# A change to a kernel

A Trainium2 kernel in raw Bass. Each change is traced through the code before it is run; then its result is given, and at the end why.

## The inputs

From the reference program:

~~~python
D_MODEL = 1024
BATCH = 1
SEQ = 512
DEPTH = 2
N_MIXERS = 2
N_HEADS = 16
HEAD_DIM = D_MODEL // N_HEADS
ATTN_WIDTH = N_HEADS * HEAD_DIM
Q_BLOCK = 128
POOL_WINDOWS = (2, 4, 8, 16)
N_POOL_GROUPS = len(POOL_WINDOWS)
POOL_GROUP_DIM = D_MODEL // N_POOL_GROUPS
D_FF = ((8 * D_MODEL // 3 + 255) // 256) * 256
N_ATTN_LAYERS = (DEPTH + 1) // 2
N_POOL_LAYERS = DEPTH // 2
EPS = 1e-6
kernel_name = "stickbreak_pool_interleaved_trunk"
_drawn_inputs = setup_inputs
def setup_inputs(seed: int = 0) -> dict:
    key = jax.random.key(seed)
    ks = jax.random.split(key, 12)
    f32 = jnp.float32
    x = jax.random.normal(ks[0], (BATCH, SEQ, D_MODEL), f32)
    mix_norm = 1.0 + 0.02 * jax.random.normal(ks[1], (DEPTH, D_MODEL), f32)
    ffn_norm = 1.0 + 0.02 * jax.random.normal(ks[2], (DEPTH, D_MODEL), f32)
    attn_w_qkv = jax.random.normal(ks[3], (N_ATTN_LAYERS, D_MODEL, 3 * ATTN_WIDTH), f32) * D_MODEL ** -0.5
    attn_q_norm = 1.0 + 0.02 * jax.random.normal(ks[4], (N_ATTN_LAYERS, HEAD_DIM), f32)
    attn_k_norm = 1.0 + 0.02 * jax.random.normal(ks[5], (N_ATTN_LAYERS, HEAD_DIM), f32)
    attn_w_o = jax.random.normal(ks[6], (N_ATTN_LAYERS, ATTN_WIDTH, D_MODEL), f32) * ATTN_WIDTH ** -0.5
    pool_w = jax.random.normal(ks[7], (N_POOL_LAYERS, N_POOL_GROUPS, POOL_GROUP_DIM, POOL_GROUP_DIM), f32) * POOL_GROUP_DIM ** -0.5
    pool_scale = 1.0 + 0.02 * jax.random.normal(ks[8], (N_POOL_LAYERS, D_MODEL), f32)
    ffn_w_gu = jax.random.normal(ks[9], (DEPTH, D_MODEL, 2 * D_FF), f32) * D_MODEL ** -0.5
    ffn_w_down = jax.random.normal(ks[10], (DEPTH, D_FF, D_MODEL), f32) * D_FF ** -0.5
    return {"x": x, "mix_norm": mix_norm, "ffn_norm": ffn_norm,
            "attn_w_qkv": attn_w_qkv, "attn_q_norm": attn_q_norm, "attn_k_norm": attn_k_norm,
            "attn_w_o": attn_w_o, "pool_w": pool_w, "pool_scale": pool_scale,
            "ffn_w_gu": ffn_w_gu, "ffn_w_down": ffn_w_down}
def setup_inputs(seed=0):
    import zlib
    import numpy as np
    out = dict(_drawn_inputs(seed))
    spreads = {}
    factors = {'mix_norm': 2.856,
     'ffn_norm': 3.239,
     'attn_q_norm': 8.0,
     'attn_k_norm': 8.0,
     'pool_scale': 5.133}
    for name, (base, spread) in spreads.items():
        noise = np.random.default_rng([zlib.crc32(name.encode()), seed]).standard_normal(out[name].shape)
        drawn = base * np.exp(spread * noise) if base else spread * noise
        out[name] = __import__('jax').numpy.asarray(drawn.astype(out[name].dtype))
    for name, factor in factors.items():
        out[name] = (out[name] * factor).astype(out[name].dtype)
    return out
~~~

## The kernel

This version passes the check below. Parts that the changes do not touch are left out, as marked.

~~~python
from contextlib import ExitStack
import numpy as np
import concourse.bass as bass
from concourse import mybir
F32, F32R, BF16, I32 = mybir.dt.float32, mybir.dt.float32r, mybir.dt.bfloat16, mybir.dt.int32
ALU, ACT = mybir.AluOpType, mybir.ActivationFunctionType
P = 128
D, SEQ, HEADS, HD = 1024, 512, 16, 64
DFF = 2816
EPS = 1e-6
KT = D // P
FT = DFF // P
QB = SEQ // P
PAIRS = HEADS // 2
WINDOWS = (2, 4, 8, 16)
GW = D // len(WINDOWS)
REACH = P + max(WINDOWS)
UK = 8
DOWN_UNITS = ((0, 8), (8, 16), (16, FT))
MASKED = -1e30
ZOFF = (0, 512, 1024, 896)
ZW = tuple(SEQ - P * i for i in range(QB))
ZCOLS = sum(ZW)
USE_WO = PAIRS
USE_GU = (USE_WO + 3, USE_WO + 3 + FT + KT + 1)
USE_DOWN = (USE_GU[0] + FT, USE_GU[1] + FT)
USE_POOL = (USE_DOWN[0] + KT - 1, USE_DOWN[0] + KT)
USE_DOWN2 = (PAIRS + 2, PAIRS + 2 + KT)
USE_LAST_DOWN = (USE_DOWN[0] + KT, USE_DOWN[0] + KT - 1, USE_DOWN2[0] + KT - 1)
RES_WO, RES_DOWN, RES_POOL = 0, (KT, 3 * KT), 2 * KT
SPLIT_FFN, SPLIT_POOL = (KT, 3 * KT), 2 * KT
SUMS, SQUARES = (0, KT + 1, 2 * KT + 1), (0, KT)
V_MIX, V_FFN, V_SCALE, V_Q, V_K = 0, 2 * KT, 4 * KT, 5 * KT, 5 * KT + 1
def build(nc, x_in, vec_in, table_in, wqkv, wo, wgu, wdown, wpool, out):
    ctx = ExitStack()
    def sb(name, shape, dt=F32, where=ctx):
        return where.enter_context(nc.sbuf_tensor(name, shape, dt))
    def sem(name):
        return ctx.enter_context(nc.semaphore(name))
    with ctx:
        X = sb("X", [P, KT, SEQ])
        HH = sb("HH", [P, KT, SEQ], F32R)
        HL = sb("HL", [P, KT, SEQ], F32R)
        RAW = [sb(f"RAW{s}", [P, UK * P]) for s in range(3)]
        WH = [sb(f"WH{s}", [P, UK * P], F32R) for s in range(3)]
        WL = [sb(f"WL{s}", [P, UK * P], F32R) for s in range(3)]
        R = sb("R", [P, SEQ])
        SQ = sb("SQ", [P, SEQ])
        SQSUM = sb("SQSUM", [P, SEQ])
        VEC = sb("VEC", [P, 5 * KT + 2])
        RT = sb("RT", [P, QB, 1])
        EPSC = sb("EPSC", [P, 1])
        ONES = sb("ONES", [P, P])
        PAIRONESF = sb("PAIRONESF", [P, P])
        PAIRONES = sb("PAIRONES", [P, P], F32R)
        IDENT = sb("IDENT", [P, P])
        IDENTB = sb("IDENTB", [P, P], BF16)
        MASKB = sb("MASKB", [P, P], BF16)
        TRIF = sb("TRIF", [P, P])
        NEGTRI = sb("NEGTRI", [P, P], F32R)
        NEGBELOW = sb("NEGBELOW", [P, P], F32R)
        NEGONES = sb("NEGONES", [P, P], F32R)
        with ExitStack() as start:
            XSQ = sb("XSQ", [P, KT, SEQ], where=start)
        with ExitStack() as attn:
            OH = sb("OH", [P, PAIRS, SEQ], F32R, attn)
            OL = sb("OL", [P, PAIRS, SEQ], F32R, attn)
            QKF = [sb(f"{n}F", [P, SEQ], where=attn) for n in "QK"]
            QKH = [sb(f"{n}H", [P, SEQ], F32R, attn) for n in "QK"]
            QKL = [sb(f"{n}L", [P, SEQ], F32R, attn) for n in "QK"]
            VT = sb("VT", [P, SEQ], where=attn)
            VH = sb("VH", [P, QB, 4, HD], F32R, attn)
            VL = sb("VL", [P, QB, 4, HD], F32R, attn)
            RS = sb("RS", [P, SEQ], where=attn)
            SQH = sb("SQH", [P, SEQ], F32R, attn)
            SQL = sb("SQL", [P, SEQ], F32R, attn)
            E = [sb(f"E{h}", [P, ZCOLS], where=attn) for h in range(2)]
            SP = [sb(f"SP{h}", [P, ZCOLS], where=attn) for h in range(2)]
            AH = [sb(f"AH{h}", [P, ZCOLS], F32R, attn) for h in range(2)]
            AL = [sb(f"AL{h}", [P, ZCOLS], F32R, attn) for h in range(2)]
        FIRST_SQ = [(SQ[:], SQH[:], SQL[:]), (E[0][:, 0:SEQ], AH[0][:, 0:SEQ], AL[0][:, 0:SEQ])]
        FIRST_RS = [RS[:], E[1][:, 0:SEQ]]
        with ExitStack() as ffn:
            FH = sb("FH", [P, FT, SEQ], F32R, ffn)
            FL = sb("FL", [P, FT, SEQ], F32R, ffn)
            G = sb("G", [P, SEQ], where=ffn)
            S = sb("S", [P, SEQ], where=ffn)
            U = sb("U", [P, SEQ], where=ffn)
            A = sb("A", [P, SEQ], where=ffn)
        Y = [G, S]
        with ExitStack() as pool_mix:
            sb("FH_FIRST", [P, 2 * KT, SEQ], F32R, pool_mix)
            BAND = sb("BAND", [P, len(WINDOWS), QB, REACH], where=pool_mix)
# ... lines 94 to 97 left out
            TABLE = sb("TABLE", [P, len(WINDOWS), 2, REACH], where=pool_mix)
        UH = FH[:, KT:2 * KT, :].rearrange("p (g x) s -> p g (x s)", x=2)
        UL = FL[:, KT:2 * KT, :].rearrange("p (g x) s -> p g (x s)", x=2)
        def bands(tiles):
            flat = tiles.rearrange("p f s -> p (f s)")[:, 0:len(WINDOWS) * QB * REACH]
            return flat.rearrange("p (g b c) -> p g b c", g=len(WINDOWS), b=QB)
        BANDH, BANDL = bands(FH[:, 0:5, :]), bands(FL[:, 0:5, :])
        PS = ctx.enter_context(nc.psum_tensor("PS", [P, 8 * 512], F32))
        def bank(b, n=1):
            return PS[:, b * 512:(b + n) * 512]
        def ref_order(row):
            return row.rearrange("p (r b) -> p b r", b=QB)
        def by_block(row):
            return row.rearrange("p (b r) -> p b r", b=QB)
        Z = [bank(0, 3)[:, 0:ZCOLS], bank(3, 3)[:, 0:ZCOLS]]
        PROJ, MISC = bank(6), bank(7)
        RES = [bank(6), bank(7)]
        WO_OUT = [bank(6), bank(7), bank(1)]
        LAST_O = bank(0)
        TOK = [bank(0, 2), bank(2, 2), bank(4, 2), bank(0, 2)]
        POOLED = [bank(b) for b in (6, 7, 2, 3, 4, 5, 6, 7)]
        GATE, UP = bank(0), bank(1)
        FIRST_SUMS = (bank(1), bank(2))
        x_loaded = [sem(f"x_loaded{i}") for i in range(4)]
        vec_loaded, table_loaded = sem("vec_loaded"), sem("table_loaded")
        raw_full = [sem(f"raw_full{s}") for s in range(3)]
        hi_ready = [sem(f"hi_ready{s}") for s in range(3)]
        lo_ready = [sem(f"lo_ready{s}") for s in range(3)]
        unit_done = [sem(f"unit_done{s}") for s in range(3)]
        stored = [sem(f"stored{i}") for i in range(2)]
        made, const_ready, tri_ready, vzero = sem("made"), sem("const_ready"), sem("tri_ready"), sem("vzero")
        eps_ready, gain_ready, ones_ready = sem("eps_ready"), sem("gain_ready"), sem("ones_ready")
        xsq_done, xsq_even, stats_done, ln_done, r_ready = sem("xsq_done"), sem("xsq_even"), sem("stats_done"), sem("ln_done"), sem("r_ready")
        hh_done, hl_done, xsum_done = sem("hh_done"), sem("hl_done"), sem("xsum_done")
        sq_one, sqsum_done = sem("sq_one"), sem("sqsum_done")
        resid_done = sem("resid_done")
        qksq_done, qksh_done, qksl_done, norm_done = sem("qksq_done"), sem("qksh_done"), sem("qksl_done"), sem("norm_done")
        rs_done, qkn_done, qkh_done, qkl_done = sem("rs_done"), sem("qkn_done"), sem("qkh_done"), sem("qkl_done")
        proj_read, misc_read = sem("proj_read"), sem("misc_read")
        vt_done, vh_done = sem("vt_done"), sem("vh_done")
        z_done, abs_done, exp_done, l_done = sem("z_done"), sem("abs_done"), sem("exp_done"), sem("l_done")
        sum2_done, sum1_done = sem("sum2_done"), sem("sum1_done")
        sp_done, sph_done, spl_done, tail_done = sem("sp_done"), sem("sph_done"), sem("spl_done"), sem("tail_done")
        prob_done, ph_done, pl_done = sem("prob_done"), sem("ph_done"), sem("pl_done")
        o_done, oh_done = sem("o_done"), sem("oh_done")
        g_done, s_done, u_done, a_done = sem("g_done"), sem("s_done"), sem("u_done"), sem("a_done")
        fh_done, fl_done = sem("fh_done"), sem("fl_done")
        tok_done, uh_done, ul_done, last_sq = sem("tok_done"), sem("uh_done"), sem("ul_done"), sem("last_sq")
        band_done, bandh_done, bandl_done = sem("band_done"), sem("bandh_done"), sem("bandl_done")
        pool_done = sem("pool_done")
        block = ctx.enter_context(nc.Block())
        @block.sync
        def _(sp):
            def load(slot, use, src, tiles=UK):
                if not (isinstance(use, int) and use == 0):
                    sp.wait_ge(lo_ready[slot], use)
                sp.dma_start(RAW[slot][:, 0:tiles * P], src).then_inc(raw_full[slot], 16)
            sp.dma_start(VEC[:], vec_in).then_inc(vec_loaded, 16)
            for i in range(4):
                sp.dma_start(X[:, 2 * i:2 * i + 2, :], x_in[:, 2 * i:2 * i + 2, :]).then_inc(x_loaded[i], 16)
# ... lines 158 to 170 left out
                def down(c, order=(0, 1, 2)):
                    for j in order:
                        k0, k1 = DOWN_UNITS[j]
                        use = c + (USE_DOWN2[layer] if j == 2 else USE_DOWN[layer])
                        if layer == 0 and isinstance(c, int):
                            use = USE_LAST_DOWN[j]
                        load(j, use, wdown[layer, c, :, k0 * P:k1 * P], k1 - k0)
# ... lines 178 to 188 left out
        def _(pool):
            nc.gpsimd.memset(IDENT[:], 0.0).then_inc(made, 1)
            nc.gpsimd.memset(IDENTB[:], 0.0).then_inc(made, 1)
            nc.gpsimd.memset(MASKB[:], MASKED).then_inc(made, 1)
            nc.gpsimd.memset(TRIF[:], -1.0).then_inc(made, 1)
            nc.gpsimd.memset(PAIRONESF[:], 0.0).then_inc(made, 1)
            pool.wait_ge(made, 5)
            for t in (IDENT, IDENTB):
                nc.gpsimd.affine_select(out=t[:], in_=t[:], compare_op=ALU.not_equal, fill=1.0, base=0,
                                        pattern=[[-1, P]], channel_multiplier=1).then_inc(const_ready, 1)
            nc.gpsimd.affine_select(out=MASKB[:], in_=MASKB[:], compare_op=ALU.is_ge, fill=0.0, base=0,
                                    pattern=[[-1, P]], channel_multiplier=1).then_inc(const_ready, 1)
            nc.gpsimd.affine_select(out=TRIF[:], in_=TRIF[:], compare_op=ALU.is_ge, fill=0.0, base=0,
                                    pattern=[[-1, P]], channel_multiplier=1).then_inc(const_ready, 1)
            for h in range(2):
                pool.wait_ge(const_ready, 4 + h)
                nc.gpsimd.memset(PAIRONESF[h * HD:(h + 1) * HD, h * HD:(h + 1) * HD], 1.0).then_inc(const_ready, 1)
            for k in range(0, KT, 2):
                pool.wait_ge(const_ready, 6)
                pool.wait_ge(x_loaded[k // 2], 16)
                nc.gpsimd.tensor_tensor(XSQ[:, k, :], X[:, k, :], X[:, k, :], ALU.mult).then_inc(xsq_even, 1)
                if k:
                    pool.wait_ge(xsq_even, k)
                    nc.gpsimd.tensor_tensor(XSQ[:, 0, :], XSQ[:, 0, :], XSQ[:, k, :], ALU.add).then_inc(xsq_even, 1)
            nc.gpsimd.memset(VH[:].bitcast(F32), 0.0).then_inc(vzero, 1)
            nc.gpsimd.memset(VL[:].bitcast(F32), 0.0).then_inc(vzero, 1)
            def qk_square(n, j):
                if j == 0:
                    pool.wait_ge(proj_read, 3 * n + 1)
                else:
                    pool.wait_ge(misc_read, 4 * n)
                pool.wait_ge(qksl_done, 2 * n + j)
                nc.gpsimd.tensor_tensor(SQ[:], QKF[j][:], QKF[j][:], ALU.mult).then_inc(qksq_done, 1)
                pool.wait_ge(norm_done, 2 * n + j)
                pool.wait_ge(qksq_done, 2 * n + (j + 1))
                nc.gpsimd.tensor_tensor(SQH[:], QKF[j][:], QKF[j][:], ALU.mult).then_inc(qksh_done, 1)
                pool.wait_ge(qksh_done, 2 * n + (j + 1))
                nc.gpsimd.tensor_tensor(SQL[:], SQ[:], SQH[:].bitcast(F32), ALU.subtract).then_inc(qksl_done, 1)
            def qk_lo(n, j):
                pool.wait_ge(qkh_done, 2 * n + (j + 1))
                nc.gpsimd.tensor_tensor(QKL[j][:], QKF[j][:], QKH[j][:].bitcast(F32), ALU.subtract)\
                    .then_inc(qkl_done, 1)
            def weights_lo(use):
                for slot in (1, 2):
                    pool.wait_ge(hi_ready[slot], use + 1)
                    nc.gpsimd.tensor_tensor(WL[slot][:], RAW[slot][:], WH[slot][:].bitcast(F32), ALU.subtract)\
                        .then_inc(lo_ready[slot], 1)
            with pool.Fori(1, PAIRS) as n:
                weights_lo(n)
                qk_square(n, 0)
                qk_square(n, 1)
                qk_lo(n, 0)
                qk_lo(n, 1)
            weights_lo(USE_WO)
            def square_sum(round_, first, tiles):
                pool.wait_ge(stats_done, round_ + 1)
                if round_ == 0:
                    pool.wait_ge(qksl_done, 2 * PAIRS)
                nc.gpsimd.memset(SQSUM[:], 0.0).then_inc(sqsum_done, 1)
                with pool.Fori(0, tiles) as c:
                    pool.wait_ge(sqsum_done, c + (SUMS[round_] + 1))
                    pool.wait_ge(resid_done, c + (first + 1))
                    pool.wait_ge(vec_loaded, 16)
                    nc.gpsimd.tensor_tensor(SQ[:], X[:, c, :], X[:, c, :], ALU.mult).then_inc(sq_one, 1)
                    pool.wait_ge(sq_one, c + (SQUARES[round_] + 1))
                    nc.gpsimd.tensor_tensor(SQSUM[:], SQSUM[:], SQ[:], ALU.add).then_inc(sqsum_done, 1)
            def ffn_mul(layer):
                with pool.Fori(0, FT) as f:
                    pool.wait_ge(s_done, f + (FT * layer + 1))
                    pool.wait_ge(u_done, f + (FT * layer + 1))
                    nc.gpsimd.tensor_tensor(A[:], U[:], S[:], ALU.mult).then_inc(a_done, 1)
            square_sum(0, RES_WO, KT)
            ffn_mul(0)
# ... lines 262 to 280 left out
        def _(act):
            def hi(slot, use):
                act.wait_ge(raw_full[slot], 16 * use + 16)
                if not (isinstance(use, int) and use == 0):
                    act.wait_ge(unit_done[slot], use)
                nc.scalar.activation(WH[slot][:], RAW[slot][:], ACT.Copy).then_inc(hi_ready[slot], 1)
            def inverse_rms(src, n, round_, to=R[:]):
                act.wait_ge(stats_done, round_ + 1)
                nc.scalar.activation(to, src, ACT.Ln, bias=EPSC[:], scale=1.0 / n).then_inc(ln_done, 1)
                act.wait_ge(ln_done, round_ + 1)
                nc.scalar.activation(to, to, ACT.Exp, scale=-0.5).then_inc(r_ready, 1)
            nc.scalar.preload_act_table_set("natural_log_exp_and_others")
            act.wait_ge(eps_ready, 1)
            def start_square(k):
                nc.scalar.activation(XSQ[:, k, :], X[:, k, :], ACT.Square).then_inc(xsq_done, 1)
            act.wait_ge(vec_loaded, 16)
            for i in range(KT // 2):
                act.wait_ge(x_loaded[i], 16)
# ... lines 299 to 301 left out
                if i == 0:
                    hi(0, 0)
                elif i < KT // 2 - 1:
                    start_square(2 * i - 1)
            hi(1, 0)
            start_square(KT - 3)
            start_square(KT - 1)
            act.wait_ge(const_ready, 6)
            nc.scalar.activation(NEGTRI[:], TRIF[:], ACT.Copy).then_inc(tri_ready, 1)
            nc.scalar.activation(PAIRONES[:], PAIRONESF[:], ACT.Copy).then_inc(tri_ready, 1)
            hi(2, 0)
            inverse_rms(bank(0), D, 0)
            def qk_rms(n, j, sums=(PROJ, MISC), rs=RS[:]):
                act.wait_ge(norm_done, 2 * n + (j + 1))
                if not isinstance(n, int):
                    act.wait_ge(qkn_done, 2 * n + j)
                if j == 0:
                    nc.scalar.activation(rs, sums[0], ACT.Ln, bias=EPSC[:], scale=1.0 / HD).then_inc(proj_read, 1)
                    act.wait_ge(proj_read, 3 * n + 2)
                else:
                    nc.scalar.activation(rs, sums[1], ACT.Ln, bias=EPSC[:], scale=1.0 / HD).then_inc(misc_read, 1)
                    act.wait_ge(misc_read, 2 if isinstance(n, int) else 4 * n + 1)
                nc.scalar.activation(rs, rs, ACT.Exp, scale=-0.5).then_inc(rs_done, 1)
            def qk_hi(n, j):
                act.wait_ge(qkn_done, 2 * n + (j + 1))
                nc.scalar.activation(QKH[j][:], QKF[j][:], ACT.Copy).then_inc(qkh_done, 1)
            for j in range(2):
                act.wait_ge((proj_read, misc_read)[j], 1)
                nc.scalar.activation(FIRST_SQ[j][0], QKF[j][:], ACT.Square).then_inc(qksq_done, 1)
                nc.scalar.activation(FIRST_SQ[j][1], QKF[j][:], ACT.Square).then_inc(qksh_done, 1)
            for j in range(2):
                qk_rms(0, j, FIRST_SUMS, FIRST_RS[j])
            for j in range(2):
                qk_hi(0, j)
            hi(0, 1)
            def score_exp(a, h):
                act.wait_ge(abs_done, 2 * a + (h + 1))
                nc.scalar.activation(E[h][:], E[h][:], ACT.Exp, scale=-1.0).then_inc(exp_done, 1)
            def score_ln(a, h):
                act.wait_ge(exp_done, 2 * a + (h + 1))
                nc.scalar.activation(E[h][:], E[h][:], ACT.Ln, bias=1.0).then_inc(l_done, 1)
            def v_hi(a):
                act.wait_ge(vt_done, a + 1)
                nc.scalar.activation(VH[:, :, 0:4:3, :], MISC.rearrange("p (b h d) -> p b h d", b=QB, h=2),
                                     ACT.Copy).then_inc(vh_done, 1)
            def probs(a, h):
                act.wait_ge(tail_done, 2 * a + (h + 1))
                nc.scalar.activation(E[h][:], Z[h], ACT.Exp).then_inc(prob_done, 1)
            def o_hi(a, src=MISC):
                act.wait_ge(o_done, a + 1)
                act.wait_ge(vec_loaded, 16)
                nc.scalar.activation(ref_order(OH[:, a, :]), by_block(src), ACT.Copy).then_inc(oh_done, 1)
            with act.Fori(0, PAIRS - 1) as a:
                n = a + 1
                hi(1, n)
                hi(2, n)
                score_exp(a, 0)
                v_hi(a)
                score_ln(a, 0)
                score_exp(a, 1)
                score_ln(a, 1)
                hi(0, n + 1)
                probs(a, 0)
                qk_rms(n, 0)
                qk_hi(n, 0)
                probs(a, 1)
                qk_rms(n, 1)
                qk_hi(n, 1)
                o_hi(a)
            a = PAIRS - 1
            hi(1, USE_WO)
            hi(2, USE_WO)
            score_exp(a, 0)
            v_hi(a)
            score_ln(a, 0)
            score_exp(a, 1)
            score_ln(a, 1)
            probs(a, 0)
            probs(a, 1)
            o_hi(a, LAST_O)
            def next_hi(c, first, gains):
                act.wait_ge(resid_done, c + (first + 1))
                act.wait_ge(vec_loaded, 16)
                nc.scalar.activation(HH[:, c, :], X[:, c, :], ACT.Copy, scale=VEC[:, bass.ds(gains + c, 1)])\
                    .then_inc(hh_done, 1)
            for c in range(KT):
                if c + 3 < KT:
                    hi(c % 3, USE_WO + c // 3 + 1)
                elif c % 3 == 0:
                    hi(0, USE_GU[0])
                next_hi(c, RES_WO, V_FFN)
            def f_hi(layer, f):
                act.wait_ge(a_done, f + (FT * layer + 1))
                act.wait_ge(vec_loaded, 16)
                nc.scalar.activation(FH[:, f, :], A[:], ACT.Copy).then_inc(fh_done, 1)
            def gate_up(layer, f):
                hi(1, f + USE_GU[layer])
                if not (isinstance(f, int) and f == 0):
                    f_hi(layer, f - 1)
                if isinstance(f, int):
                    inverse_rms(MISC, D, layer * 2 + 1)
                act.wait_ge(g_done, f + (FT * layer + 1))
                nc.scalar.activation(S[:], G[:], ACT.Silu).then_inc(s_done, 1)
                hi(0, f + (USE_GU[layer] + 1))
            def ffn(layer):
# ... lines 407 to 409 left out
                f_hi(layer, FT - 1)
                def down(c, last=False):
                    hi(1, c + USE_DOWN[layer])
                    hi(2, c + USE_DOWN2[layer])
                    if not last:
                        hi(0, c + (USE_DOWN[layer] + 1))
                def store(c, j):
                    act.wait_ge(resid_done, c + (RES_DOWN[1] + 1))
                    act.dma_start(out[:, c, :], Y[j][:]).then_inc(stored[j], 16)
# ... lines 419 to 442 left out
            def token_hi(g):
                if g % 2:
                    act.wait_ge(unit_done[g // 2], USE_POOL[g // 2] + 1)
                else:
                    act.wait_ge(tok_done, g // 2 + 1)
                act.wait_ge(unit_done[1], USE_LAST_DOWN[1] + 1)
                nc.scalar.activation(UH[:, g, :], TOK[g], ACT.Copy).then_inc(uh_done, 1)
            def band_hi(g):
                act.wait_ge(band_done, 2 * g + 2)
                act.wait_ge(unit_done[0], USE_LAST_DOWN[0] + 1)
                nc.scalar.activation(BANDH[:, g], BAND[:, g], ACT.Copy).then_inc(bandh_done, 1)
            def pool_square(c):
                if c >= QB:
                    act.wait_ge(sqsum_done, SUMS[2] + c - QB + (c == QB))
                nc.scalar.activation(XSQ2[:, c % QB, :], X[:, c, :], ACT.Square).then_inc(xsq_done, 1)
# ... lines 458 to 477 left out
        def _(dve):
            def lo(slot, use):
                dve.wait_ge(hi_ready[slot], use + 1)
                nc.vector.tensor_tensor(WL[slot][:], RAW[slot][:], WH[slot][:].bitcast(F32), ALU.subtract)\
                    .then_inc(lo_ready[slot], 1)
            nc.vector.memset(EPSC[:], EPS).then_inc(eps_ready, 1)
            nc.vector.memset(ONES[:], 1.0).then_inc(ones_ready, 1)
            nc.vector.memset(NEGONES[:].bitcast(F32), -1.0).then_inc(tri_ready, 1)
            dve.wait_ge(vec_loaded, 16)
            def add_square(k):
                if k == KT:
                    dve.wait_ge(xsq_even, KT - 1)
                else:
                    dve.wait_ge(xsq_done, (k + 1) // 2)
                if k > 3:
                    dve.wait_ge(xsum_done, k // 2 - 1)
                nc.vector.tensor_tensor(SQSUM[:], XSQ[:, 1, :] if k == 3 else SQSUM[:], XSQ[:, k % KT, :], ALU.add)\
                    .then_inc(xsum_done, 1)
            nc.vector.tensor_scalar(VEC[:, V_Q:V_Q + 1], VEC[:, V_Q:V_Q + 1], HD ** -0.5, None, ALU.mult)\
                .then_inc(gain_ready, 1)
            for k in range(KT):
                dve.wait_ge(hh_done, k + 1)
                nc.vector.scalar_tensor_tensor(HL[:, k, :], X[:, k, :], VEC[:, V_MIX + k:V_MIX + k + 1],
                                               HH[:, k, :].bitcast(F32), ALU.mult, ALU.subtract).then_inc(hl_done, 1)
                if k == 1:
                    lo(0, 0)
                if k == 5:
                    add_square(3)
            lo(1, 0)
            dve.wait_ge(const_ready, 6)
            nc.vector.tensor_scalar(NEGBELOW[:], TRIF[:], -1.0, -1.0, ALU.mult, ALU.add).then_inc(tri_ready, 1)
            add_square(5)
            add_square(7)
            add_square(KT)
            lo(2, 0)
            def scale_qk(n, j):
                dve.wait_ge(unit_done[j], n + 1)
                if isinstance(n, int):
                    dve.wait_ge(r_ready, 1)
                else:
                    dve.wait_ge(qkl_done, 2 * n + (j - 1))
                nc.vector.tensor_tensor(QKF[j][:], (PROJ, MISC)[j], R[:], ALU.mult)\
                    .then_inc((proj_read, misc_read)[j], 1)
            def scale_v(n):
                dve.wait_ge(unit_done[2], n + 1)
                nc.vector.tensor_tensor(VT[:], PROJ, R[:], ALU.mult).then_inc(proj_read, 1)
            def qk_norm(n, j, rs=RS[:]):
                dve.wait_ge(rs_done, 2 * n + (j + 1))
                dve.wait_ge(gain_ready, 1)
                nc.vector.scalar_tensor_tensor(QKF[j][:], QKF[j][:], VEC[:, V_Q + j:V_Q + j + 1], rs,
                                               ALU.mult, ALU.mult).then_inc(qkn_done, 1)
            def first_lo(j):
                whole, hi_, lo_ = FIRST_SQ[j]
                dve.wait_ge(qksh_done, j + 1)
                nc.vector.tensor_tensor(lo_, whole, hi_.bitcast(F32), ALU.subtract).then_inc(qksl_done, 1)
            def first_qk_lo(j):
                dve.wait_ge(qkh_done, j + 1)
                nc.vector.tensor_tensor(QKL[j][:], QKF[j][:], QKH[j][:].bitcast(F32), ALU.subtract)\
                    .then_inc(qkl_done, 1)
            scale_qk(0, 0)
            first_lo(0)
            scale_qk(0, 1)
            first_lo(1)
            qk_norm(0, 0, FIRST_RS[0])
            qk_norm(0, 1, FIRST_RS[1])
            first_qk_lo(0)
            first_qk_lo(1)
            scale_v(0)
            lo(0, 1)
            def score_abs(a, h):
                dve.wait_ge(z_done, 2 * a + (h + 1))
                nc.vector.tensor_scalar(E[h][:].bitcast(I32), Z[h].bitcast(I32), 0x7FFFFFFF, None, ALU.bitwise_and)\
                    .then_inc(abs_done, 1)
            def softplus(a, h):
                dve.wait_ge(l_done, 2 * a + (h + 1))
                nc.vector.scalar_tensor_tensor(SP[h][:], Z[h], 0.0, E[h][:], ALU.max, ALU.add).then_inc(sp_done, 1)
                for i, done in ((2, sp_done), (1, sum2_done)):
                    own = SP[h][:, ZOFF[i] + P:ZOFF[i] + ZW[i]]
                    dve.wait_ge(done, 2 * a + (h + 1))
                    nc.vector.tensor_tensor(own, own, SP[h][:, ZOFF[i + 1]:ZOFF[i + 1] + ZW[i + 1]], ALU.add)\
                        .then_inc(sum2_done if i == 2 else sum1_done, 1)
                dve.wait_ge(sum1_done, 2 * a + (h + 1))
                nc.vector.tensor_copy(AH[h][:], SP[h][:]).then_inc(sph_done, 1)
                dve.wait_ge(sph_done, 2 * a + (h + 1))
                nc.vector.tensor_tensor(AL[h][:], SP[h][:], AH[h][:].bitcast(F32), ALU.subtract).then_inc(spl_done, 1)
            def v_lo(a):
                dve.wait_ge(vh_done, a + 1)
                nc.vector.tensor_tensor(VL[:, :, 0:4:3, :], MISC.rearrange("p (b h d) -> p b h d", b=QB, h=2),
                                        VH[:, :, 0:4:3, :].bitcast(F32), ALU.subtract).then_inc(misc_read, 1)
            def probs_split(a, h):
                dve.wait_ge(prob_done, 2 * a + (h + 1))
                nc.vector.tensor_copy(AH[h][:], E[h][:]).then_inc(ph_done, 1)
                dve.wait_ge(ph_done, 2 * a + (h + 1))
                nc.vector.tensor_tensor(AL[h][:], E[h][:], AH[h][:].bitcast(F32), ALU.subtract).then_inc(pl_done, 1)
            def o_lo(a, src=MISC):
                dve.wait_ge(oh_done, a + 1)
                nc.vector.tensor_tensor(ref_order(OL[:, a, :]), by_block(src), ref_order(OH[:, a, :].bitcast(F32)),
                                        ALU.subtract)\
                    .then_inc(misc_read, 1)
            with dve.Fori(0, PAIRS - 1) as a:
                n = a + 1
                score_abs(a, 0)
                score_abs(a, 1)
                v_lo(a)
                softplus(a, 0)
                scale_qk(n, 0)
                softplus(a, 1)
                scale_qk(n, 1)
                lo(0, n + 1)
                probs_split(a, 0)
                qk_norm(n, 0)
                probs_split(a, 1)
                qk_norm(n, 1)
                scale_v(n)
                o_lo(a)
            a = PAIRS - 1
            score_abs(a, 0)
            score_abs(a, 1)
            v_lo(a)
            softplus(a, 0)
            softplus(a, 1)
            probs_split(a, 0)
            probs_split(a, 1)
            o_lo(a, LAST_O)
            def residual(c, done_sem, done, src):
                dve.wait_ge(done_sem, done)
                nc.vector.tensor_tensor(X[:, c, :], src, X[:, c, :], ALU.add).then_inc(resid_done, 1)
            def next_lo(c, before, gains):
                dve.wait_ge(hh_done, c + (before + 1))
                nc.vector.scalar_tensor_tensor(HL[:, c, :], X[:, c, :], VEC[:, bass.ds(gains + c, 1)],
                                               HH[:, c, :].bitcast(F32), ALU.mult, ALU.subtract).then_inc(hl_done, 1)
            for c in range(KT):
                residual(c, unit_done[c % 3], USE_WO + c // 3 + 1, WO_OUT[c % 3])
                if c + 3 < KT:
                    lo(c % 3, USE_WO + c // 3 + 1)
                elif c % 3 == 0:
                    lo(0, USE_GU[0])
                next_lo(c, SPLIT_FFN[0], V_FFN)
            def f_lo(layer, f):
                dve.wait_ge(fh_done, f + (FT * layer + 1))
                nc.vector.tensor_tensor(FL[:, f, :], A[:], FH[:, f, :].bitcast(F32), ALU.subtract).then_inc(fl_done, 1)
            def gate_up(layer, f):
                lo(1, f + USE_GU[layer])
                if not (isinstance(f, int) and f == 0):
                    f_lo(layer, f - 1)
                if isinstance(f, int):
                    dve.wait_ge(r_ready, layer * 2 + 2)
                dve.wait_ge(unit_done[0], f + (USE_GU[layer] + 1))
                nc.vector.tensor_tensor(G[:], GATE, R[:], ALU.mult).then_inc(g_done, 1)
                lo(0, f + (USE_GU[layer] + 1))
                dve.wait_ge(unit_done[1], f + (USE_GU[layer] + 1))
                nc.vector.tensor_tensor(U[:], UP, R[:], ALU.mult).then_inc(u_done, 1)
            def ffn(layer):
# ... lines 631 to 633 left out
                f_lo(layer, FT - 1)
                def down(c, j, last=False):
                    lo(1, c + USE_DOWN[layer])
                    lo(2, c + USE_DOWN2[layer])
# ... lines 638 to 670 left out
            def token_lo(g):
                dve.wait_ge(uh_done, g + 1)
                nc.vector.tensor_tensor(UL[:, g, :], TOK[g], UH[:, g, :].bitcast(F32), ALU.subtract)\
                    .then_inc(ul_done, 1)
            def band_lo(g):
                dve.wait_ge(bandh_done, g + 1)
                nc.vector.tensor_tensor(BANDL[:, g], BAND[:, g], BANDH[:, g].bitcast(F32), ALU.subtract)\
                    .then_inc(bandl_done, 1)
            def pool_residual(c):
                dve.wait_ge(pool_done, c + 1)
                nc.vector.scalar_tensor_tensor(X[:, c, :], POOLED[c], VEC[:, V_SCALE + c:V_SCALE + c + 1], X[:, c, :],
                                               ALU.mult, ALU.add).then_inc(resid_done, 1)
# ... lines 683 to 702 left out
        def _(pe):
            def passes(out_, wh, wl, xh, xl, start, stop=False, check=False):
                nc.tensor.matmul(out_, wh, xh, start=start, stop=False, skip_group_check=check)
                nc.tensor.matmul(out_, wh, xl, start=False, stop=False, skip_group_check=check)
                return nc.tensor.matmul(out_, wl, xh, start=False, stop=stop, skip_group_check=check)
            def unit(slot, use, out_, xh, xl, x0=0, tiles=UK, first=True, last=True, step=None, w0=0):
                pe.wait_ge(lo_ready[slot], use + 1)
                for k in range(tiles):
                    if step is not None:
                        pe.wait_ge(hl_done, step + k + 1)
                    w = slice((w0 + k) * P, (w0 + k + 1) * P)
                    mm = passes(out_, WH[slot][:, w], WL[slot][:, w], xh[:, x0 + k, :], xl[:, x0 + k, :],
                                first and k == 0, last and k == tiles - 1)
                return mm
            def project(n, j):
                if j == 1:
                    pe.wait_ge(misc_read, 4 * n - 1)
                else:
                    pe.wait_ge(proj_read, 3 * n)
                unit(j, n, MISC if j == 1 else PROJ, HH, HL).then_inc(unit_done[j], 1)
            def project_part(j, out_, k0, k1):
                mm = unit(j, 0, out_, HH, HL, x0=k0, tiles=k1 - k0, first=k0 == 0, last=k1 == KT, w0=k0)
                if k1 == KT:
                    mm.then_inc(unit_done[j], 1)
            def qk_sums(n, j, out_, hi_=SQH[:], lo_=SQL[:]):
                pe.wait_ge(qksl_done, 2 * n + (j + 1))
                nc.tensor.matmul(out_, PAIRONES[:], hi_, start=True, stop=False)
                nc.tensor.matmul(out_, PAIRONES[:], lo_, start=False, stop=True).then_inc(norm_done, 1)
            def keep_warm(times):
                for _ in range(times):
                    nc.tensor.matmul(bank(5)[:, 0:P], ONES[:], ONES[:], start=True, stop=True)
            pe.wait_ge(ones_ready, 1)
            keep_warm(24)
            unit(0, 0, PROJ, HH, HL, step=0).then_inc(unit_done[0], 1)
            project_part(1, MISC, 0, 3)
            pe.wait_ge(xsum_done, KT // 2)
            nc.tensor.matmul(bank(0), ONES[:], SQSUM[:], start=True, stop=True).then_inc(stats_done, 1)
            project_part(1, MISC, 3, KT)
            pe.wait_ge(proj_read, 1)
            project_part(2, PROJ, 0, 3)
            pe.wait_ge(tri_ready, 4)
            qk_sums(0, 0, FIRST_SUMS[0])
            project_part(2, PROJ, 3, 4)
            qk_sums(0, 1, FIRST_SUMS[1], *FIRST_SQ[1][1:])
            project_part(2, PROJ, 4, KT)
            keep_warm(4)
            pe.wait_ge(const_ready, 6)
            pe.wait_ge(vzero, 2)
            def scores(a):
                pe.wait_ge(qkl_done, 2 * a + 2)
                for h in range(2):
                    hp = slice(h * HD, (h + 1) * HD)
                    for i in range(QB):
                        passes(Z[h][:, ZOFF[i]:ZOFF[i] + ZW[i]], QKH[1][hp, i * P:(i + 1) * P],
                               QKL[1][hp, i * P:(i + 1) * P], QKH[0][hp, i * P:], QKL[0][hp, i * P:],
                               start=i < 3, check=True)
                    for i in range(QB):
                        mm = nc.tensor.matmul(Z[h][:, ZOFF[i]:ZOFF[i] + P], IDENTB[:], MASKB[:], start=False,
                                              stop=True, skip_group_check=True)
                    mm.then_inc(z_done, 1)
            def turn_v(a):
                pe.wait_ge(proj_read, 3 * a + 3)
                pe.wait_ge(misc_read, 4 * a + 2)
                for b in range(QB):
                    mm = nc.tensor.transpose(MISC[:, b * P:(b + 1) * P], VT[:, b * P:(b + 1) * P], IDENT[:])
                mm.then_inc(vt_done, 1)
            def tails(a, h):
                pe.wait_ge(spl_done, 2 * a + (h + 1))
                for part in (AH[h], AL[h]):
                    for i in range(QB):
                        for j in range(i, min(i + 2, QB)):
                            later = NEGBELOW if i else NEGONES
                            mm = nc.tensor.matmul(Z[h][:, ZOFF[i] + (j - i) * P:ZOFF[i] + ZW[i]],
                                                  NEGTRI[:] if i == j else later[:],
                                                  part[:, ZOFF[j]:ZOFF[j] + ZW[j]],
                                                  start=False, stop=True, skip_group_check=True)
                mm.then_inc(tail_done, 1)
            def mix_values(a, out_=MISC, heads=range(2)):
                for h in heads:
                    pe.wait_ge(pl_done, 2 * a + (h + 1))
                    vh = VH[:, :, 2 * h:2 * h + 2, :].rearrange("p b h d -> p b (h d)")
                    vl = VL[:, :, 2 * h:2 * h + 2, :].rearrange("p b h d -> p b (h d)")
                    for i in range(QB):
                        z = slice(ZOFF[i], ZOFF[i] + ZW[i])
                        mm = passes(out_[:, i * P:], vh[:, i, :], vl[:, i, :], AH[h][:, z], AL[h][:, z],
                                    start=h == 0 and i == 0, stop=h == 1 and i == QB - 1)
                if h == 1:
                    mm.then_inc(o_done, 1)
            with pe.Fori(0, PAIRS - 1) as a:
# ... lines 792 to 801 left out
                qk_sums(n, 1, MISC)
                unit(2, n, PROJ, HH, HL, x0=4, tiles=KT - 4, first=False, w0=4).then_inc(unit_done[2], 1)
                pe.wait_ge(misc_read, 4 * a + 5)
                mix_values(a)
# ... lines 806 to 808 left out
            def output_part(c, k0, k1):
                mm = unit(c % 3, USE_WO + c // 3, WO_OUT[c % 3], OH, OL, x0=k0, tiles=k1 - k0, first=k0 == 0,
                          last=k1 == KT, w0=k0)
                if k1 == KT:
                    mm.then_inc(unit_done[c % 3], 1)
# ... lines 814 to 832 left out
            def sum_squares():
                nc.tensor.matmul(MISC, ONES[:], SQSUM[:], start=True, stop=True).then_inc(stats_done, 1)
            def gate_up(layer, f):
                first = isinstance(f, int)
                if not (first and layer == 0):
                    pe.wait_ge(g_done, f + FT * layer)
                unit(0, f + USE_GU[layer], GATE, HH, HL, step=SPLIT_FFN[layer] if first else None)\
                    .then_inc(unit_done[0], 1)
                if first:
                    pe.wait_ge(sqsum_done, SUMS[2 * layer] + (KT - 1 if layer else KT + 1))
                    sum_squares()
                if not (first and layer == 0):
                    pe.wait_ge(u_done, f + FT * layer)
                unit(1, f + USE_GU[layer], UP, HH, HL).then_inc(unit_done[1], 1)
# ... lines 847 to 850 left out
                def down(c, j, order=(0, 1, 2), uses=None):
                    pe.wait_ge(resid_done, c + (RES_DOWN[layer] - 1))
                    for u in order:
                        k0, k1 = DOWN_UNITS[u]
                        pe.wait_ge(fl_done, FT * layer + k1)
                        use = uses[u] if uses else c + (USE_DOWN2[layer] if u == 2 else USE_DOWN[layer])
                        unit(u, use, RES[j], FH, FL, x0=k0, tiles=k1 - k0, first=u == order[0], last=u == order[2])\
                            .then_inc(unit_done[u], 1)
# ... lines 859 to 867 left out
            def token_products(g):
# ... lines 869 to 872 left out
                for k in range(2):
                    pe.wait_ge(hl_done, SPLIT_POOL + 2 * g + k + 1)
                    w = slice((g % 2 * 2 + k) * GW, (g % 2 * 2 + k + 1) * GW)
                    for b in range(QB):
                        t = slice(b * P, (b + 1) * P)
                        mm = passes(TOK[g][:, b * GW:(b + 1) * GW], HH[:, 2 * g + k, t], HL[:, 2 * g + k, t],
                                    WH[slot][:, w], WL[slot][:, w], start=k == 0 and b % 2 == 0, stop=k == 1, check=True)
                mm.then_inc(unit_done[slot] if g % 2 else tok_done, 1)
            def token_stats():
                pe.wait_ge(sqsum_done, SUMS[1] + KT)
                pe.wait_ge(resid_done, 2 * KT)
                for b in range(QB):
                    nc.tensor.matmul(MISC[:, b:b + 1], SQSUM[:, b * P:(b + 1) * P], ONES[:, 0:1],
                                     start=b == 0, stop=False, skip_group_check=True)
                pe.wait_ge(last_sq, 1)
                for b in range(QB):
                    mm = nc.tensor.matmul(MISC[:, b:b + 1], A[:, b * P:(b + 1) * P], ONES[:, 0:1],
                                          start=False, stop=True, skip_group_check=True)
                mm.then_inc(stats_done, 1)
            def windows(c):
                g, ch = c // 2, c % 2 * P
                pe.wait_ge(ul_done, g + 1)
                pe.wait_ge(bandl_done, g + 1)
                if c >= KT - 2:
                    pe.wait_ge(resid_done, RES_POOL + c - 5)
                for b in range(QB):
                    cols = min(REACH, SEQ - b * P)
                    mm = passes(POOLED[c][:, b * P:b * P + cols], UH[:, g, b * GW + ch:b * GW + ch + P],
                                UL[:, g, b * GW + ch:b * GW + ch + P], BANDH[:, g, b, 0:cols], BANDL[:, g, b, 0:cols],
                                start=b == 0, stop=b == QB - 1, check=True)
                mm.then_inc(pool_done, 1)
# ... lines 904 to 909 left out
def kernel(x, mix_norm, ffn_norm, attn_w_qkv, attn_q_norm, attn_k_norm, attn_w_o,
# ... lines 911 to 913 left out
    def tiles(v):
        return np.asarray(v).reshape(-1, P).T
# ... lines 916 to 934 left out
    for name, a in arrays.items():
        ins[f"in_{name}"] = np.ascontiguousarray(a)
        args.append(nc.dram_tensor(f"in_{name}", ins[f"in_{name}"].shape, F32, kind="ExternalInput").ap())
    out = nc.dram_tensor("out_y", (P, KT, SEQ), F32, kind="ExternalOutput").ap()
# ... lines 939 to 943 left out
~~~

## The check

Each version is built for the chip and then run in the instruction-level simulator with its race detector on. The run must end, and the outputs must be finite and agree with the reference within bounds. A version can fail by a data race, a semaphore race, a deadlock, NaN or inf, wrong values, a read of memory that it has not written, or a refusal by the build. The simulator fills memory that was never written with NaN and refuses most reads of bytes that still belong to an earlier tile. The race detector takes semaphore waits and drains, with what follows from them, as order. Queue order serves between TensorE's matmuls and transposes, except in the row-tile case below; on another engine it does not order a compute instruction's write after an earlier compute instruction's read, whatever the distance. It also counts as data races, when nothing orders them, two engines on one PSUM bank and 32-partition quadrant, reads included; two matmuls from different row tiles of one tiling mode into one bank and quadrant; and two Pool instructions in which different Q7 cores both read or both write the same 16 partitions, the cores being counted from each operand's start partition. A wait on an engine's compute instruction covers its earlier compute instructions. Most reads of SBUF or PSUM bytes last written under another tensor's name are refused, padding included.

## Change 1, to the kernel above

~~~diff
--- before.py
+++ after.py
@@ -66,8 +66,9 @@
             OH = sb("OH", [P, PAIRS, SEQ], F32R, attn)
             OL = sb("OL", [P, PAIRS, SEQ], F32R, attn)
             QKF = [sb(f"{n}F", [P, SEQ], where=attn) for n in "QK"]
-            QKH = [sb(f"{n}H", [P, SEQ], F32R, attn) for n in "QK"]
-            QKL = [sb(f"{n}L", [P, SEQ], F32R, attn) for n in "QK"]
+            QD = sb("QD", [P, 2, SEQ], F32R, attn)
+            KS = sb("KS", [P, 2, SEQ], F32R, attn)
+            QL = sb("QL", [P, SEQ], F32R, attn)
             VT = sb("VT", [P, SEQ], where=attn)
             VH = sb("VH", [P, QB, 4, HD], F32R, attn)
             VL = sb("VL", [P, QB, 4, HD], F32R, attn)
@@ -107,6 +108,8 @@
             return PS[:, b * 512:(b + n) * 512]
         def ref_order(row):
             return row.rearrange("p (r b) -> p b r", b=QB)
+        def own(h):
+            return slice(h * HD, (h + 1) * HD)
         def by_block(row):
             return row.rearrange("p (b r) -> p b r", b=QB)
         Z = [bank(0, 3)[:, 0:ZCOLS], bank(3, 3)[:, 0:ZCOLS]]
@@ -132,7 +135,8 @@
         sq_one, sqsum_done = sem("sq_one"), sem("sqsum_done")
         resid_done = sem("resid_done")
         qksq_done, qksh_done, qksl_done, norm_done = sem("qksq_done"), sem("qksh_done"), sem("qksl_done"), sem("norm_done")
-        rs_done, qkn_done, qkh_done, qkl_done = sem("rs_done"), sem("qkn_done"), sem("qkh_done"), sem("qkl_done")
+        rs_done, qkn_done, qkh_done = sem("rs_done"), sem("qkn_done"), sem("qkh_done")
+        ql_done, kl_done = sem("ql_done"), sem("kl_done")
         proj_read, misc_read = sem("proj_read"), sem("misc_read")
         vt_done, vh_done = sem("vt_done"), sem("vh_done")
         z_done, abs_done, exp_done, l_done = sem("z_done"), sem("abs_done"), sem("exp_done"), sem("l_done")
@@ -224,11 +228,16 @@
                 nc.gpsimd.tensor_tensor(SQH[:], QKF[j][:], QKF[j][:], ALU.mult).then_inc(qksh_done, 1)
                 pool.wait_ge(qksh_done, 2 * n + (j + 1))
                 nc.gpsimd.tensor_tensor(SQL[:], SQ[:], SQH[:].bitcast(F32), ALU.subtract).then_inc(qksl_done, 1)
-            def qk_lo(n, j):
-                pool.wait_ge(qkh_done, 2 * n + (j + 1))
-                nc.gpsimd.tensor_tensor(QKL[j][:], QKF[j][:], QKH[j][:].bitcast(F32), ALU.subtract)\
-                    .then_inc(qkl_done, 1)
+            def q_lo(n):
+                pool.wait_ge(qksl_done, 2 * n + 2)
+                for h in range(2):
+                    pool.wait_ge(qkh_done, 6 * n + (h + 1))
+                    if h:
+                        pool.wait_ge(ql_done, 2 * n + 1)
+                    nc.gpsimd.tensor_tensor(QL[own(h), :], QKF[0][own(h), :], QD[own(h), h, :].bitcast(F32),
+                                            ALU.subtract).then_inc(ql_done, 1)
             def weights_lo(use):
+                pool.wait_ge(ql_done, 2 * use)
                 for slot in (1, 2):
                     pool.wait_ge(hi_ready[slot], use + 1)
                     nc.gpsimd.tensor_tensor(WL[slot][:], RAW[slot][:], WH[slot][:].bitcast(F32), ALU.subtract)\
@@ -237,8 +246,7 @@
                 weights_lo(n)
                 qk_square(n, 0)
                 qk_square(n, 1)
-                qk_lo(n, 0)
-                qk_lo(n, 1)
+                q_lo(n)
             weights_lo(USE_WO)
             def square_sum(round_, first, tiles):
                 pool.wait_ge(stats_done, round_ + 1)
@@ -323,8 +331,12 @@
                     act.wait_ge(misc_read, 2 if isinstance(n, int) else 4 * n + 1)
                 nc.scalar.activation(rs, rs, ACT.Exp, scale=-0.5).then_inc(rs_done, 1)
             def qk_hi(n, j):
-                act.wait_ge(qkn_done, 2 * n + (j + 1))
-                nc.scalar.activation(QKH[j][:], QKF[j][:], ACT.Copy).then_inc(qkh_done, 1)
+                for half in range(2 - j):
+                    for h in range(2):
+                        act.wait_ge(qkn_done, 2 * n + (j + 1))
+                        act.wait_ge(vec_loaded, 16)
+                        nc.scalar.activation((QD, KS)[j][own(h ^ half), h, :], QKF[j][own(h), :], ACT.Copy)\
+                            .then_inc(qkh_done, 1)
             for j in range(2):
                 act.wait_ge((proj_read, misc_read)[j], 1)
                 nc.scalar.activation(FIRST_SQ[j][0], QKF[j][:], ACT.Square).then_inc(qksq_done, 1)
@@ -363,8 +375,8 @@
                 hi(0, n + 1)
                 probs(a, 0)
                 qk_rms(n, 0)
+                probs(a, 1)
                 qk_hi(n, 0)
-                probs(a, 1)
                 qk_rms(n, 1)
                 qk_hi(n, 1)
                 o_hi(a)
@@ -514,8 +526,8 @@
                 dve.wait_ge(unit_done[j], n + 1)
                 if isinstance(n, int):
                     dve.wait_ge(r_ready, 1)
-                else:
-                    dve.wait_ge(qkl_done, 2 * n + (j - 1))
+                elif j == 0:
+                    dve.wait_ge(ql_done, 2 * n)
                 nc.vector.tensor_tensor(QKF[j][:], (PROJ, MISC)[j], R[:], ALU.mult)\
                     .then_inc((proj_read, misc_read)[j], 1)
             def scale_v(n):
@@ -530,18 +542,24 @@
                 whole, hi_, lo_ = FIRST_SQ[j]
                 dve.wait_ge(qksh_done, j + 1)
                 nc.vector.tensor_tensor(lo_, whole, hi_.bitcast(F32), ALU.subtract).then_inc(qksl_done, 1)
-            def first_qk_lo(j):
-                dve.wait_ge(qkh_done, j + 1)
-                nc.vector.tensor_tensor(QKL[j][:], QKF[j][:], QKH[j][:].bitcast(F32), ALU.subtract)\
-                    .then_inc(qkl_done, 1)
+            def first_q_lo():
+                for h in range(2):
+                    dve.wait_ge(qkh_done, h + 1)
+                    nc.vector.tensor_tensor(QL[own(h), :], QKF[0][own(h), :], QD[own(h), h, :].bitcast(F32),
+                                            ALU.subtract).then_inc(ql_done, 1)
+            def k_lo(n):
+                for h in range(2):
+                    dve.wait_ge(qkh_done, 6 * n + (h + 5))
+                    nc.vector.tensor_tensor(KS[own(1 - h), h, :], QKF[1][own(h), :], KS[own(h), h, :].bitcast(F32),
+                                            ALU.subtract).then_inc(kl_done, 1)
             scale_qk(0, 0)
             first_lo(0)
             scale_qk(0, 1)
             first_lo(1)
             qk_norm(0, 0, FIRST_RS[0])
             qk_norm(0, 1, FIRST_RS[1])
-            first_qk_lo(0)
-            first_qk_lo(1)
+            first_q_lo()
+            k_lo(0)
             scale_v(0)
             lo(0, 1)
             def score_abs(a, h):
@@ -589,6 +607,7 @@
                 probs_split(a, 1)
                 qk_norm(n, 1)
                 scale_v(n)
+                k_lo(n)
                 o_lo(a)
             a = PAIRS - 1
             score_abs(a, 0)
@@ -749,13 +768,15 @@
             pe.wait_ge(const_ready, 6)
             pe.wait_ge(vzero, 2)
             def scores(a):
-                pe.wait_ge(qkl_done, 2 * a + 2)
+                pe.wait_ge(ql_done, 2 * a + 2)
+                pe.wait_ge(kl_done, 2 * a + 2)
                 for h in range(2):
-                    hp = slice(h * HD, (h + 1) * HD)
                     for i in range(QB):
-                        passes(Z[h][:, ZOFF[i]:ZOFF[i] + ZW[i]], QKH[1][hp, i * P:(i + 1) * P],
-                               QKL[1][hp, i * P:(i + 1) * P], QKH[0][hp, i * P:], QKL[0][hp, i * P:],
-                               start=i < 3, check=True)
+                        z, keys = Z[h][:, ZOFF[i]:ZOFF[i] + ZW[i]], slice(i * P, (i + 1) * P)
+                        nc.tensor.matmul(z, KS[:, h, keys], QD[:, h, i * P:], start=i < 3, stop=False,
+                                         skip_group_check=True)
+                        nc.tensor.matmul(z, KS[own(h), h, keys], QL[own(h), i * P:], start=False, stop=False,
+                                         skip_group_check=True)
                     for i in range(QB):
                         mm = nc.tensor.matmul(Z[h][:, ZOFF[i]:ZOFF[i] + P], IDENTB[:], MASKB[:], start=False,
                                               stop=True, skip_group_check=True)
~~~

### Trace

1. The hunks, in order.
- Allocation: `QKH`, `QKL` (four [P, SEQ] tiles) become `QD`, `KS` ([P, 2, SEQ]) and `QL` ([P, SEQ]).
- Helper `own(h)`: partitions 0-63 or 64-127.
- Semaphores: `qkl_done` becomes `ql_done` and `kl_done`.
- Pool: `qk_lo` becomes `q_lo`; `weights_lo` gains a wait on `ql_done`.
- ScalarE: `qk_hi` makes 4 copies for Q and 2 for K; `probs(a, 1)` moves ahead of `qk_hi(n, 0)`.
- VectorE: `scale_qk` waits on `ql_done` for j = 0 only; `first_q_lo` and `k_lo` are new; `k_lo(n)` sits before `o_lo(a)`.
- TensorE: `scores` uses a K=128 matmul and a K=64 matmul per block, into the same Z banks.

2. Space. The attention stage goes from 100 to 102 KiB: OH and OL 32, QKF 4, QD, KS and QL 10, VT 2, VH and VL 8, RS, SQH and SQL 6, E, SP, AH and AL 40. The base is X, HH and HL 48, RAW, WH and WL 36, R, SQ and SQSUM 6, constants about 4.7. The sum is about 196.7 KiB against about 208 usable, so more than 5 KiB stays free.

3. Overlays after the 2 KiB shift. XSQ (16 KiB) still lies under OH alone. FH covers 0-44 KiB, which includes QD and KS; FL starts at 44, now on QL. G and S (88-92) fall on AH[1]; U and A on AL[0]. G is written after `unit_done[0]` of the gate unit, behind every attention matmul on TensorE; S follows `g_done`, U follows `unit_done[1]`, and A follows S and U. FH and FL follow `a_done`. No attention read is left open.

4. What is computed? For h = 0, `qk_hi(n, 0)` writes QD[0:64, 0] and QD[64:128, 0], both the high part of head 0; for h = 1, QD[64:128, 1] and QD[0:64, 1]. KS[own(h), h] holds K's high part, and `k_lo` writes KS[own(1 - h), h] with the remainder. So `KS[:, h, keys]` against `QD[:, h, i * P:]` gives Khi·Qhi + Klo·Qhi, and `KS[own(h), h, keys]` against `QL[own(h), ...]` adds Khi·Qlo. These are the three products of the old `passes`. Every byte of QD, KS and QL is written under its own name before `scores`.

5. Operand legality. In `k_lo` both SBUF inputs start at own(h), one quadrant, so the mixed-quadrant hang that the Trainium skill describes for VectorE does not arise; only the output starts 64 partitions away. The ScalarE copies shift by 64 likewise, with 64 partitions each starting on a quadrant. The K=64 operands both start at 0 or both at 64. `softplus` binds a local `own`, but only inside itself, so `k_lo` sees the helper.

6. PSUM groups. For i = 0, 1, 2 the K=128 matmul has start true, once in each bank; i = 3 (columns 896-1023) uses bank 1 after i = 1 with start false. It finds clear bits there, overwrites, and the QL product and mask then add. Do row tiles collide? Row tile 0 at K=64 goes only to Z[0], and row tile 64 only to Z[1], banks 3-5. The K=128 matmuls are another tiling mode. No pair from two row tiles of one mode meets in a bank.

7. Counts. `qkh_done` rises by 4 + 2 = 6 per n. For n = 0, `first_q_lo` waits for 1 and 2, and `k_lo(0)` for 5 and 6. For n = 4, `q_lo` waits for 25 and 26, and `k_lo` for 29 and 30. For n = 7 the last wait is 48 of 48. `ql_done` is 2 from VectorE plus 2 for each of n = 1..7, 16 in all; `kl_done` likewise. `scores(7)` waits for 16 of each, and `weights_lo(USE_WO)` for 16.

8. Can `ql_done` be met by the wrong increments? VectorE adds 1 and 2. Pool first waits for 2 in `weights_lo(1)`, so its own increments 3 and up come later. The wait for 3 inside `q_lo(1)` needs Pool's h = 0. No value has two candidates.

9. Pool cores. The h = 1 half of `q_lo` starts at partition 64, so by the check cores 0-3 serve partitions 64-127, where full-width Pool instructions use cores 4-7. Before h = 0, `pool.wait_ge(qksl_done, 2 * n + 2)` completes everything earlier; before h = 1, `ql_done >= 2n + 1` completes h = 0; after h = 1, `weights_lo(n + 1)` waits for `2 * (n + 1)`. The odd instruction is fenced on both sides, including at the last trip.

10. Does `scale_qk(n, 1)` overwrite QKF[1] while `k_lo(n - 1)` may still be reading it? Its wait is gone, and VectorE queue order does not cover a write after a read. With a = n - 1, `score_abs(a, 0)` waits on `z_done`, which TensorE raises after `pe.wait_ge(kl_done, 2 * a + 2)`. That is both increments of `k_lo(n - 1)`. At n = 1 it is 2, at n = 7 it is 14. The reads are ordered through TensorE.

11. The other reads of QKF. Pool reads QKF[0] and QKF[1] in `qk_square` and QKF[0] in `q_lo`; `ql_done >= 2n` in `scale_qk(n, 0)` covers them, and `scale_qk(n, 1)` comes later on the same queue. ScalarE's third and fourth Q copies are not covered by Pool's wait for `6n + 2`, but `k_lo` waits for `6n + 5` on the same engine, which covers earlier ScalarE work.

12. Overwrites of QD, KS and QL. `qk_hi(n, 0)` follows `qkn_done` from `qk_norm(n, 0)`, which follows `z_done >= 2a + 2` on VectorE, so TensorE has read all three; Pool's read of QD is behind `ql_done >= 2n`. QL is written by Pool after `qkh_done >= 6n + 1`, behind that same chain. `k_lo(n)`'s KS write also follows `z_done`. `scores` does not wait on copies 3 and 4 of QD by name, but `kl_done` descends from `qkh_done` 5 and 6, which cover them.

13. Deadlock from the moved `probs(a, 1)`. `qk_hi(n, 0)` now stands behind `tail_done` for h = 1. Its consumers are `q_lo(n)`, last in Pool's trip, and `k_lo(n)`, late in VectorE's. `tails(a, 1)` needs `softplus(a, 1)`, which precedes both. `qk_square(n, 1)` needs no `qkh_done`. VectorE takes `probs_split(a, 1)` before `qk_norm(n, 1)`, which agrees with ScalarE's order. `k_lo(n)` needs `qk_hi(n, 1)`, which stands ahead of `o_hi(a)`, so `o_lo(a)` is not in the circle. Part of TensorE's loop is left out; the one printed wait there that stands behind the later copies before `scores(a + 1)` is `pe.wait_ge(misc_read, 4 * a + 5)`, through `qk_rms(n, 1)` on ScalarE, and it comes late in the loop, just before `mix_values(a)`.

14. Weighing. The layout, counts, Pool fences and PSUM groups agree. The riskiest new access is `scale_qk(n, 1)` writing QKF[1] after `k_lo(n - 1)`; it is closed by `pe.wait_ge(kl_done, 2 * a + 2)` through `z_done`. No fault stands in the printed lines, so the forecast is that this version passes.

Verdict before the run: it passes the check (chance of passing: 88 in 100).

### Result

The version passed the check.

## Why change 1 passed

A near version failed with a data race:

~~~text
RaceCondition: Serialization hazard (Pool instruction with Q7 core 0 reading SBUF partitions 64-79 then Pool instruction with Q7 core 4 reading SBUF partitions 64-79): the earlier instruction is Pool instruction #35 and engine Pool is only synchronized with Pool instructions through #34 when the current instruction issues; two Q7 cores both reading, or both writing, the same 16 SBUF partitions at the same time can corrupt data and hang the Pool engine (seen on trn2 hardware). Make the Pool engine wait for the earlier instruction's completion before it issues the current one.
Earlier instruction:
[cut]
~~~

From that version to this one:

~~~diff
--- before.py
+++ after.py
@@ -238,4 +238,5 @@
                                             ALU.subtract).then_inc(ql_done, 1)
             def weights_lo(use):
+                pool.wait_ge(ql_done, 2 * use)
                 for slot in (1, 2):
                     pool.wait_ge(hi_ready[slot], use + 1)
~~~

The likeliest place to break was Pool's half-width subtraction in `q_lo`. By the check's rule the Q7 cores count from the operand's start partition, so the `h = 1` instruction on `own(1)` has core 0 on partitions 64-79, while a full-width Pool instruction has core 4 there. Two cores reading the same 16 partitions at once is a hazard that the message reports as seen on trn2.

Before it, `pool.wait_ge(qksl_done, 2 * n + 2)` and `pool.wait_ge(ql_done, 2 * n + 1)` complete the earlier Pool work. After it, the next Pool instruction is the full-width `WL` subtraction in `weights_lo(n + 1)`, and `pool.wait_ge(ql_done, 2 * use)` holds that back: 2(n + 1) is the count after both halves of trip n, and 16 for `USE_WO`.

The near version lacks only that wait. Its message has core 0, then core 4, on 64-79, with Pool synchronized through #34 when #35 is the earlier instruction. The pair is likely `q_lo`'s second half and the next `weights_lo`; the cut message does not name it. The remaining `hi_ready` wait follows ScalarE's `hi`, whose printed waits do not include `ql_done`.

The kernel before the change used full-width `qk_lo`, so in that subtraction each core kept its own partitions.

The trace in hindsight. Step 9 decided it: it placed cores 0-3 on partitions 64-127 for `h = 1`, and named the fences on both sides, the last trip included; the count of 16 for that trip stands in step 7. The near version's failure confirms that the later fence is needed.

The pass settles, in the simulator, step 10's doubt about `QKF[1]` and step 13's about the moved `probs(a, 1)`. Step 13 rested partly on TensorE's left-out loop lines and said so. Step 14 named the `QKF[1]` write as the riskiest access; the near version's run shows the Pool fence to be a needed one.

To carry over. When a full-width Pool instruction is split into halves by partition, recount the Q7 cores from each operand's start partition, and look for a completion wait both before and after the half that starts away from 0, across the loop's back edge too.
